# A change to a kernel

A Trainium2 kernel in raw Bass. Each change is traced through the code before it is run; then its result is given, and at the end why.

## The inputs

From the reference program:

~~~python
D_MODEL = 1024
BATCH = 1
SEQ = 512
DEPTH = 2
GRID_W = 64
CTX_LEN = 256
HEAD_DIM = 64
BRANCH_WIDTH = D_MODEL // 2
N_BRANCH = 4
NA_HEADS = BRANCH_WIDTH // HEAD_DIM
NA_KR = 8
NA_KC = 16
SW_HEADS = BRANCH_WIDTH // HEAD_DIM
SW_KV_HEADS = 2
SW_WINDOW = 128
SW_BLOCK = 128
GLA_HEADS = 4
GLA_DK = BRANCH_WIDTH // 2
GLA_DV = BRANCH_WIDTH
GLA_RANK = 16
GLA_TAU = 16.0
GLA_CHUNK = 64
HY_WIDTH = BRANCH_WIDTH
HY_CONV = 3
HY_EMB = 33
HY_FFN = 64
HY_TARGET = 1e-2
HY_FAST_PCT = 0.3
HY_SLOW_PCT = 1.5
ROPE_BASE = 10000.0
EPS = 1e-6
NEG_INF = -1e30
F32 = jnp.float32
IN_WIDTHS = (
    BRANCH_WIDTH, BRANCH_WIDTH, BRANCH_WIDTH, BRANCH_WIDTH,
    BRANCH_WIDTH, SW_KV_HEADS * HEAD_DIM, SW_KV_HEADS * HEAD_DIM, BRANCH_WIDTH,
    GLA_DK, GLA_DK, GLA_DV, GLA_RANK, GLA_RANK, BRANCH_WIDTH,
    3 * HY_WIDTH, BRANCH_WIDTH,
    N_BRANCH * D_MODEL,
)
IN_TOTAL = sum(IN_WIDTHS)
kernel_name = "hybrid_dit_parallel_mixers"
_drawn_inputs = setup_inputs
def setup_inputs(seed: int = 0) -> dict:
    key = jax.random.key(seed)
    ks = jax.random.split(key, 28)
    nrm = lambda k, shape, scale: jax.random.normal(k, shape, jnp.float32) * scale
    d = D_MODEL
    return {
        "x": nrm(ks[0], (BATCH, SEQ, d), 1.0),
        "c": nrm(ks[1], (BATCH, d), 1.0),
        "ctx": nrm(ks[2], (BATCH, CTX_LEN, d), 1.0),
        "c_ctx": nrm(ks[3], (d,), 1.0),
        "norm_w": 1.0 + nrm(ks[4], (DEPTH, d), 0.02),
        "w_mod": nrm(ks[5], (DEPTH, d, 3 * d), d ** -0.5),
        "b_mod": nrm(ks[6], (DEPTH, 3 * d), 0.01),
        "w_in": nrm(ks[7], (DEPTH, d, IN_TOTAL), d ** -0.5),
        "rpb": nrm(ks[8], (DEPTH, NA_HEADS, 2 * NA_KR - 1, 2 * NA_KC - 1), 0.5),
        "sink": nrm(ks[9], (DEPTH, SW_HEADS), 0.5),
        "w_alpha_up": nrm(ks[10], (DEPTH, 2, GLA_RANK, GLA_DK), GLA_RANK ** -0.5),
        "b_alpha": nrm(ks[11], (DEPTH, 2, GLA_DK), 0.1),
        "gla_norm_w": 1.0 + nrm(ks[12], (DEPTH, GLA_DV // GLA_HEADS), 0.02),
        "conv_w": nrm(ks[13], (DEPTH, HY_CONV, 3 * HY_WIDTH), HY_CONV ** -0.5),
        "conv_b": nrm(ks[14], (DEPTH, 3 * HY_WIDTH), 0.01),
        "filt_w1": nrm(ks[15], (DEPTH, HY_EMB, HY_FFN), HY_EMB ** -0.5),
        "filt_b1": nrm(ks[16], (DEPTH, HY_FFN), 0.1),
        "filt_w2": nrm(ks[17], (DEPTH, HY_FFN, HY_FFN), HY_FFN ** -0.5),
        "filt_b2": nrm(ks[18], (DEPTH, HY_FFN), 0.1),
        "filt_w3": nrm(ks[19], (DEPTH, HY_FFN, HY_FFN), HY_FFN ** -0.5),
        "filt_b3": nrm(ks[20], (DEPTH, HY_FFN), 0.1),
        "filt_freq": 1.0 + nrm(ks[21], (DEPTH, HY_FFN), 0.02),
        "filt_wout": nrm(ks[22], (DEPTH, HY_FFN, 2 * HY_WIDTH), HY_FFN ** -0.5),
        "filt_bias": nrm(ks[23], (DEPTH, HY_WIDTH), 0.5),
        "w_branch": nrm(ks[24], (DEPTH, N_BRANCH, BRANCH_WIDTH, d), BRANCH_WIDTH ** -0.5),
        "w_out": nrm(ks[25], (DEPTH, d, d), d ** -0.5),
        "final_norm_w": 1.0 + nrm(ks[26], (d,), 0.02),
    }
def setup_inputs(seed=0):
    import zlib
    import numpy as np
    out = dict(_drawn_inputs(seed))
    spreads = {}
    factors = {'b_mod': 2.842,
     'sink': 8.0,
     'b_alpha': 2.767,
     'gla_norm_w': 7.987,
     'conv_b': 22.799,
     'filt_freq': 8.0,
     'final_norm_w': 8.388,
     'rpb': 5.449}
    for name, (base, spread) in spreads.items():
        noise = np.random.default_rng([zlib.crc32(name.encode()), seed]).standard_normal(out[name].shape)
        drawn = base * np.exp(spread * noise) if base else spread * noise
        out[name] = __import__('jax').numpy.asarray(drawn.astype(out[name].dtype))
    for name, factor in factors.items():
        out[name] = (out[name] * factor).astype(out[name].dtype)
    return out
~~~

## The kernel

This version passes the check below. Parts that the changes do not touch are left out, as marked.

~~~python
import math
from contextlib import ExitStack
import numpy as np
import concourse.bass as bass
from concourse import mybir
F32 = mybir.dt.float32
F32R = mybir.dt.float32r
BF16 = mybir.dt.bfloat16
I32 = mybir.dt.int32
ALU = mybir.AluOpType
ACT = mybir.ActivationFunctionType
AX = mybir.AxisListType.X
D_MODEL, SEQ, CTX, DEPTH = 1024, 512, 256, 2
T = SEQ + CTX
# ... lines 15 to 30 left out
TILES = {
    "D": [("u", i, UH + 128 * i, False) for i in range(12)] + [("gd", i, GH + 128 * i, False) for i in range(4)],
# ... lines 33 to 37 left out
    "B": [("kb", 0, KB, True), ("vb", 0, VB, True)] + [("qb", i, QB, False) for i in range(4)]
         + [("gb", i, GB + 128 * i, False) for i in range(4)],
}
MIXERS = ("D", "C", "A", "B")
BRANCH = {"A": 0, "B": 1, "C": 2, "D": 3}
MOD_TILES = 3 * KT
BRANCH_TILES = 6
MOD_AT = {"start": [(0, m) for m in range(2 * KT)],
          "norm0": [(0, m) for m in range(2 * KT, 2 * KT + 5)],
          "Dc": [(0, m) for m in range(2 * KT + 5, MOD_TILES)] + [(1, m) for m in range(20)],
          "norm1": [(1, m) for m in range(20, MOD_TILES)]}
HYENA_MODS = (MOD_AT["Dc"][:6], MOD_AT["Dc"][15:], [])
FILTER_MODS = MOD_AT["Dc"][6:15]
MOD_PLACES = ("start", "norm0", "Dc", "norm1")
MOD_NO = {lm: n for n, lm in enumerate(lm for p in MOD_PLACES for lm in MOD_AT[p])}
def mods(place):
    return [("mod",) + lm for lm in MOD_AT[place]]
def tile_order():
    order = mods("start")
    for L in range(DEPTH):
        order += mods(f"norm{L}")
        for b in MIXERS:
            for i, ti in enumerate(TILES[b]):
                order.append(("proj", L) + ti[:2])
                if (L, b, i) == (0, "C", 1):
                    order += mods("Dc")
# ... lines 64 to 74 left out
Y_AT = {"D": 0, "C": 3072, "A": 6144, "B": 9216}
KSPEC, FWD, INV, FWD_C, INV_C = 3072, 7168, 9216, 11264, 12288
# ... lines 77 to 82 left out
BQ, BK, BV, BROPE, BTMP = 12288, 15360, 16128, 16896, 17920
VT_AT = {"C": GAT, "A": AP_, "B": BTMP + 3072}
# ... lines 85 to 88 left out
FHF, FHB, FDEC = ZSPEC, ZSPEC + 2048, HV
# ... lines 90 to 93 left out
MOD_COL = {"start": 3 * 512, "norm0": 2 * 512, "Dc": T, "norm1": 6 * 512}
NORM_COL = 4 * 512
VALUES = ("va", "vb", "vg")
# ... lines 97 to 99 left out
def build(nc, wstream, xT, params, zembT, filt_w, filt_wout, decay, dft, dft_c, idft, idft_c,
          bias, rope, rot, alpha_w, masks_f, masks_b, masks_u, x_mid, v_mid, out):
    with ExitStack() as ctx:
# ... lines 103 to 119 left out
        rotm = sb("rotm", [128, 128])
# ... lines 121 to 123 left out
        mod = sb("mod", [128, DEPTH, MOD_TILES, 2])
# ... lines 125 to 129 left out
        pf = ctx.enter_context(nc.psum_tensor("psum", [128, 8 * 512], F32))
        def at(off, *shape):
            n = int(np.prod(shape))
            v = ar[:, off:off + n]
            if len(shape) == 1:
                return v
            names = "abcd"[:len(shape)]
            return v.rearrange(f"p ({' '.join(names)}) -> p {' '.join(names)}",
                               **{k: s for k, s in zip(names, shape)})
# ... lines 139 to 151 left out
        mod_tr = sem("mod_tr")
        mod_done = sem("mod_done")
# ... lines 154 to 157 left out
        v_done = sem("v_done")
# ... lines 159 to 164 left out
        tile_ready = sem("tile_ready")
        drained = [sem("drained0"), sem("drained1")]
# ... lines 167 to 188 left out
        hy_inv = sem("hy_inv")
# ... lines 190 to 215 left out
        rope_in = sem("rope_in")
        rope_rot = sem("rope_rot")
        rope_done = sem("rope_done")
# ... lines 219 to 242 left out
                eng.wait_ge(mg_unit, MG(key[1]) + 4 * key[2] + key[3] + 1)
            else:
                eng.wait_ge(tile_ready, tile_no[key[1:]] + 1)
        def next_split(key, ahead=2):
            n = SPLIT_NO[key] + ahead
            return n if n < len(SPLITS) else None
        def value_no(L, what, i):
            return 9 * L + {"vg": 0, "va": 4, "vb": 8}[what] + i
        def width(L, needed):
            return T if L < DEPTH - 1 or needed else SEQ
        def pair(t):
            return (t % 2) * 1024
# ... lines 255 to 261 stand in the diff
            eng.drain().then_inc(phase_done, 1)
        def barrier(eng, n):
            arrive(eng)
            eng.wait_ge(phase_done, 4 * n)
        def filter_steps(nt):
            return 4 + 3 * nt
        def dec_at(run):
            return at(FWD_C if run == 2 else FDEC, 4, 512)
        def spectrum_pair(nt, i):
            first = i if 2 * i < nt else nt // 2 + i
            return first, first + nt // 2
        def early_parts(eng, L, part):
            for what, i, _, _ in TILES["C"][:2]:
# ... lines 275 to 278 left out
        def units(mixer, L):
            nq = 4 + (2 if L < DEPTH - 1 else 0)
# ... lines 281 to 291 left out
        for L in range(DEPTH):
            for b in ("A", "B"):
# ... lines 294 to 297 left out
        hy_runs = [(0, False), (0, True), (1, False)]
        HYN = {False: dict(nt=4, t0=0, n=SEQ), True: dict(nt=2, t0=4, n=CTX)}
        HYT = [HYN[is_c]["nt"] for _, is_c in hy_runs]
# ... lines 301 to 338 left out
        def _(pool):
# ... lines 340 to 349 left out
            def spectrum_products(L):
# ... lines 351 to 354 left out
                for j in (1, 3):
                    zc, zn, kc, kn = zs[:, j, :], zs[:, 4 + j, :], ks[:, j, :], ks[:, 4 + j, :]
                    for out, a, b, op in ((t1, zn, kn, ALU.mult), (t2, zn, kc, ALU.mult), (zn, zc, kn, ALU.mult),
                                          (zn, zn, t2, ALU.add), (zc, zc, kc, ALU.mult), (zc, zc, t1, ALU.subtract)):
# ... lines 359 to 363 left out
            pool.dma_start(at(FW_C, 192)[0:64, :], filt_w[0]).then_inc(ctx_in, 16)
            pool.dma_start(at(X_AT, KT, T), xT).then_inc(x_in, 16)
            for dst, src in ((rotm[:, :], rot), (ident_b[:, :], masks_b[:, 0:128]),
                             (bmask[:, :, :], masks_b[:, 128:384].rearrange("p (a b) -> p a b", a=2)),
                             (cmask[:, :, :], masks_b[:, 384:384 + 2 * T].rearrange("p (a b) -> p a b", a=2)),
                             (umask[:, :, :], masks_u.rearrange("p (a b) -> p a b", a=2))):
                pool.dma_start(dst, src).then_inc(mask_in, 16)
            for L in range(DEPTH):
                last = L == DEPTH - 1
                if L == 0:
                    barrier(pool, PH(L, "filter"))
                    pool.wait_ge(norm_ps, 1)
# ... lines 376 to 386 stand in the diff
                pool.wait_ge(v_done, value_no(L, "va", 3) + 1)
                pool.dma_start(v_mid[L].rearrange("(t p) c -> p t c", p=128), at(AV, 6, 512)[:, 0:4, :]).then_inc(v_out, 16)
                pool.wait_ge(v_out, 16 * (L + 1))
                rows = v_mid[L].rearrange("(r c) f -> r c f", c=GRID_W)
                for j, c0 in enumerate(NATTEN_COL0):
                    for k in range(2):
                        for r in range(4):
                            pool.dma_start(at(AVB[j], 2, 512)[32 * r:32 * r + 32, k, :],
                                           rows[4 * k + r, c0:c0 + 32, :]).then_inc(vblk_in, 16)
                for j in range(2, 4):
                    pool.wait_ge(at_max, unit0[L, "A"] + 8 * (j - 1))
                    pool.dma_start(at(ABIAS + 2048 * (j % 2), 8, 256), bias[L, j]).then_inc(bias_in[j % 2], 16)
                pool.wait_ge(at_o, unit0[L, "A"] + len(units("A", L)))
                pool.dma_start(at(BROPE, 2, 512), rope).then_inc(rope_in, 16)
                pool.wait_ge(at_y, last_at_y(L, "B"))
# ... lines 402 to 414 left out
        def _(pe):
            def mod_tile(L, m, place):
                key = ("mod", L, m)
                j = MOD_AT[place].index((L, m))
                if j == 0 and MOD_PLACES.index(place) >= 2:
                    pe.wait_ge(mod_done, MOD_PLACES.index(place))
# ... lines 421 to 434 left out
            def split_product(out, w, src, k, first, last):
                pe.matmul(out, w_hi[:, w, k, :], h_hi[:, k, src], start=first, stop=False)
                pe.matmul(out, w_hi[:, w, k, :], h_lo[:, k, src], start=False, stop=False)
                return pe.matmul(out, w_lo[:, w, k, :], h_hi[:, k, src], start=False, stop=last)
            def transpose_values(L, mixer, what, i):
                n = value_no(L, what, i)
                wait_tile(pe, L, what, i)
                if n:
                    pe.wait_ge(v_done, n)
# ... lines 444 to 447 left out
            def project(L, mixer, tiles):
                turned = None
                for n in tiles:
# ... lines 451 to 456 left out
                    for c0, c1 in ((0, SEQ), (SEQ, width(L, need))):
                        if c1 == c0:
                            continue
                        for k in range(KT):
                            if n == 0 and mixer == "D" and c0 == 0:
                                pe.wait_ge(h_ready, 2 * KT * L + k + 1)
                            mm = split_product(pf[:, pair(t) + c0:pair(t) + c1], SPLIT_NO[key] % 2, slice(c0, c1), k,
                                               k == 0, k == KT - 1)
                    mm.then_inc(tile_ready, 1)
                    if mixer == "A" and n == 0:
                        gla_squares(L, 1)
                    if mixer == "A" and n == 1:
                        pe.wait_ge(gl_rd, 4 * (L + 1))
# ... lines 470 to 475 stand in the diff
                        pe.wait_ge(mod_done, MOD_PLACES.index(f"norm{L}") + 1)
                    if (L, mixer) == (1, "D"):
                        filter_step(HYN[False], 2, n)
            def filter_step(c, run, step):
                nt, n = c["nt"], c["n"]
                base_d, base_a = FD(run), FA(run)
                h3, wo = at(FH0, 512)[0:64, :], at(FWO, 1024)[0:64, :]
                if step < 3:
                    k = step
                    ze, w123 = at(FZE_C if run == 1 else FZE, 512 if run != 1 else CTX), at(FW_C if run == 1 else FW, 3, 64)
                    src = (ze[0:33, 0:n], at(FH0, 512)[0:64, 0:n], at(FH1, 512)[0:64, 0:n])[k]
                    w = w123[0:33, 0, :] if k == 0 else w123[0:64, k, :]
# ... lines 488 to 493 left out
                    pe.matmul(pf[0:64, 2048:2048 + n], w, src, start=True, stop=True).then_inc(filt_pe, 1)
# ... lines 495 to 509 left out
                else:
                    i, p = divmod(step - 4 - nt, 2)
                    if (i, p) == (0, 0):
                        pe.wait_ge(filt_dve, base_d + 3 + 2 * nt + 2)
                        pe.wait_ge(*((fwd_in, 16 * (hy_runs[run][0] + 1)) if nt == 4 else (dftc_in, 32)))
# ... lines 515 to 518 left out
                    src = hs if 2 * i < nt else hd
# ... lines 520 to 523 left out
                    for t in range(nt // 2):
                        mm = pe.matmul(pf[:, 512 * (5 + p):512 * (6 + p)], fwd[:, p * nt // 2 + t, 128 * i:128 * i + 128],
                                       src[:, p * nt // 2 + t, :], start=(t == 0), stop=(t == nt // 2 - 1))
# ... lines 527 to 533 left out
            def hyena(run):
                L, is_c = hy_runs[run]
# ... lines 536 to 543 left out
                if not is_c:
                    for j in range(6 if L < DEPTH - 1 else 4):
# ... lines 546 to 553 left out
                    pe.wait_ge(hy_ztok, ZT(L) + (6 if L < DEPTH - 1 else 4))
# ... lines 555 to 564 left out
                for lm in HYENA_MODS[run]:
                    mod_tile(*lm, "Dc")
# ... lines 567 to 569 left out
                for cc in range(4):
# ... lines 571 to 574 left out
                    for p in range(2):
                        for j in range(nt):
                            src = at(KSPEC, 8, 512)[:, j if j < lt else nt + j - lt, f] if p == 0 else \
                                zs[:, lt + j if j < lt else nt + j, f]
                            mm = pe.matmul(pf[:, col + p * n // 2:col + (p + 1) * n // 2], src, inv[:, p * nt + j, :],
                                           start=(j == 0), stop=(j == nt - 1))
                    mm.then_inc(hy_inv, 1)
            def gla_alpha(L, hp, d):
                N = 2 * L + hp
                lr = at(LR, T)
                if (hp, d) == (0, 0):
                    wait_tile(pe, L, "lr", 0)
                    pe.wait_ge(aw_in, 16 * (L + 1))
                    pe.wait_ge(hy_out, 4 * len([r for r in hy_runs if r[0] <= L]))
                elif d == 0:
                    pe.wait_ge(v_done, value_no(L, "vg", 3) + 1)
# ... lines 591 to 613 left out
            def gla(L):
# ... lines 615 to 624 left out
                for hp in range(2):
# ... lines 626 to 656 left out
                        pe.wait_ge(gl_atc, 4 * N + 2 * e + 2)
                        pe.wait_ge(gl_state, 2 * N + 2)
                        for tt in range(nto):
                            o = pf[:, base + 128 * tt:base + 128 * tt + 128]
                            pe.matmul(o, v[:, tt, vc], A[:, e, 0, 128 * tt:128 * tt + 128], start=True, stop=False)
                            pe.matmul(o, v[:, tt, vc], A[:, e, 1, 128 * tt:128 * tt + 128], start=False, stop=False)
                            for p in range(2):
                                for d in range(2):
                                    mm = pe.matmul(o[:, 64 * p:64 * p + 64], S[rows, d, state_slot(d, 2 * tt + p), :],
                                                   E[rows, d, 0, 128 * tt + 64 * p:128 * tt + 64 * p + 64],
                                                   start=False, stop=(p == 1 and d == 1))
                        mm.then_inc(gl_o, 1)
# ... lines 669 to 682 stand in the diff
                v_ = at(AV, 6, 512) if A else at(BV, 6, 128)
                pt_at = APT if A else BTMP + 1280
                us = units(mixer, L)
                u0 = unit0[L, mixer]
                wait_tile(pe, L, "ga" if A else "gb", 3)
                wait_tile(pe, L, "ga" if A else "gb", 2)
                pe.wait_ge(v_done, value_no(L, "va" if A else "vb", 3 if A else 0) + 1)
                if not A:
                    pe.wait_ge(rope_done, 5 * (L + 1))
                    pe.wait_ge(at_y, last_at_y(L, "A"))
                def scores(n):
                    q, i, p = us[n]
# ... lines 695 to 718 left out
                def transposes(n):
                    q, i, p = us[n]
                    P = at((AP_ if A else BTMP) + 640 * p, 640)
                    pe.wait_ge(at_p, u0 + n + 1)
                    if n >= 2:
                        pe.wait_ge(at_ptc[p], (u0 + n) // 2)
                    nb = len(key_blocks(mixer, q))
                    for c in range(min(nb, 4)):
                        mm = pe.transpose(pf[:, 2048 + 512 * p + 128 * c:2048 + 512 * p + 128 * c + 128],
                                          P[:, 128 * c:128 * c + 128], ident[:, :])
                    if nb == 5:
                        pe.wait_ge(at_y, qt0[L, mixer] + turned[0])
                        pe.wait_ge(at_ptc[1 - p], (u0 + n + 1) // 2)
                        mm = pe.transpose(pf[:, 3072:3200], P[:, 512:640], ident[:, :])
                    mm.then_inc(at_pt, 1)
# ... lines 734 to 754 left out
                        for p in range(2):
                            pe.wait_ge(at_ptc[p], (u0 + n) // 2 + 1)
                    turned[0] = q + 1
                    if qt0[L, mixer] + q:
                        pe.wait_ge(at_y, qt0[L, mixer] + q)
                    pe.wait_ge(at_on, qt0[L, mixer] + q + 1)
                    o = at(AO if A else BTMP + 2560, 512)
                    for f in range(4):
                        mm = pe.transpose(pf[:, 3072 + 128 * f:3072 + 128 * f + 128], o[:, 128 * f:128 * f + 128], ident[:, :])
                    mm.then_inc(at_ot, 1)
                scores(0)
                scores(1)
# ... lines 767 to 775 stand in the diff
                        turn(q - 1, n)
                    values(n)
                    values(n + 1)
                turn(us[-1][0])
            def merge(L):
                g0, s0 = POS["gate", L, 0, 0], SPLIT_NO["gate", L, 0, 0]
                last = L == DEPTH - 1
                pe.wait_ge(at_y, last_at_y(L, "B"))
                with pe.Fori(0, KT // 2) as it:
                    for v in range(8):
                        bi = v % 4
                        n = g0 + gate_place(v)
                        nb = g0 + BRANCH_TILES * (v // 4) + (2, 5)[bi // 2]
# ... lines 789 to 791 left out
                        src = y["ABCD"[bi]]
                        for c0, c1 in ((0, SEQ), (SEQ, T)):
                            if last and c0:
                                continue
                            for k in range(4):
                                mm = pe.matmul(pf[:, 2048 * (v % 2) + 1024 + c0:2048 * (v % 2) + 1024 + c1],
                                               slot_br[:, nb % SLOTS, bi % 2, k, :], src[:, k, c0:c1],
# ... lines 799 to 824 left out
            for step in range(filter_steps(4)):
                filter_step(HYN[False], 0, step)
                if step == 0:
                    pe.wait_ge(csil_ready, 1)
                    pe.wait_ge(const_in, 16)
                mod_tile(*MOD_AT["start"][step], "start")
            barrier(pe, PH(0, "filter"))
            for L in range(DEPTH):
                norm(L)
                for lm in MOD_AT[f"norm{L}"]:
                    mod_tile(*lm, f"norm{L}")
                if L == 0:
# ... lines 837 to 856 stand in the diff
            mm = pe.matmul(pf[:, NORM_COL:NORM_COL + SEQ], ones[:, :], at(NSQ_AT[DEPTH][0], T)[:, 0:SEQ], start=True, stop=True)
            mm.then_inc(norm_ps, 1)
        @block.scalar
        def _(act):
            def high_part(n):
                key = SPLITS[n]
                act.wait_ge(ring_full[slot(key)], 16 * turns(key))
                act.activation(w_hi[:, n % 2], slot_tile[:, slot(key)], ACT.Copy).then_inc(split_hi, 1)
            def drain_tile(L, name, i, need, dst, func, scale=1.0, rows=128):
                t = tile_no[L, name, i]
                w = width(L, need)
                act.wait_ge(tile_ready, t + 1)
                src = pf[0:rows, pair(t):pair(t) + w]
                act.activation(dst, src, func, scale=scale).then_inc(drained[t % 2], 1)
            def drain(L, mixer):
                for n, (what, i, _, need) in enumerate(TILES[mixer]):
# ... lines 873 to 888 left out
                    elif what in VALUES:
                        drain_tile(L, what, i, need, at(VT_AT[mixer] + T * (value_no(L, what, i) % 2), T), ACT.Copy)
# ... lines 891 to 900 left out
                    else:
                        off = {"ka": AK, "qb": BQ, "kb": BK, "qg": GQ, "kg": GK}[what]
                        drain_tile(L, what, i, need, at(off + T * i, T)[:, 0:w], ACT.Copy,
                                   scale=HD ** -0.5 if what[0] == "q" else 1.0)
                    if (L, mixer) == (1, "D"):
# ... lines 906 to 913 left out
            def filter_step(c, run, step):
# ... lines 915 to 920 left out
                elif step == 3 + nt:
                    act.wait_ge(filt_dve, bd + 3 + 2 * nt)
                    for j in range(2 * nt):
                        if j >= 2:
                            act.wait_ge(filt_pe, FP(run) + 3 + 2 * nt + j - 1)
                        src = at(FHF if j % 2 == 0 else FHB, 4, 512)[:, j // 2, :]
                        act.activation(at(FABS + 512 * (j % 2), 512), src, ACT.Abs).then_inc(filt_act, 1)
            def square(n, k):
                w = T if n < DEPTH else SEQ
# ... lines 930 to 941 left out
            def hyena(run):
                L, is_c = hy_runs[run]
                c = HYN[is_c]
                if not is_c:
                    for j in range(6 if L < DEPTH - 1 else 4):
# ... lines 947 to 1002 left out
            def attention(L, mixer):
# ... lines 1004 to 1020 left out
                def copies(n):
                    q, i, p = us[n]
                    nb = len(key_blocks(mixer, q))
                    act.wait_ge(at_pt, u0 + n + 1)
                    if n >= 2:
                        act.wait_ge(at_o, u0 + n - 1)
                    PT = at(pt_at + 640 * p, 640)
                    w = 128 * min(nb, 4)
                    ins = act.activation(PT[:, 0:w], pf[:, 2048 + 512 * p:2048 + 512 * p + w], ACT.Copy)
                    if nb == 5:
                        ins = act.activation(PT[:, 512:640], pf[:, 3072:3200], ACT.Copy)
                    ins.then_inc(at_ptc[1], 1)
# ... lines 1033 to 1041 stand in the diff
                        q = us[n][0]
                        act.wait_ge(at_sum, QB(L) + q + 1)
                        act.activation(stat[:, q % 2, 3, :], stat[:, q % 2, 3, :], ACT.Exp).then_inc(at_sink, 1)
            def merge(L):
                w = width(L, False)
                g0, s0 = POS["gate", L, 0, 0], SPLIT_NO["gate", L, 0, 0]
                with act.Fori(0, KT // 2) as it:
                    for v in range(8):
                        act.wait_ge(mg_unit, 8 * it + (MG(L) + v + 1))
                        act.wait_ge(mg_prod, 8 * it + (MG(L) + v + 1))
                        act.activation(at(MGATE + T * (v % 2), T)[:, 0:w], pf[:, 2048 * (v % 2):2048 * (v % 2) + w],
                                       ACT.Sigmoid).then_inc(mg_gate, 1)
# ... lines 1054 to 1070 left out
                filter_step(HYN[False], 0, step)
                if step == 8:
                    act.wait_ge(x_in, 16)
                if step >= 8:
                    square(0, step - 8)
            barrier(act, PH(0, "filter"))
            for L in range(DEPTH):
                norm(L, at(X_AT, KT, T))
                if L == 0:
                    high_part(0)
                    high_part(1)
                drain(L, "D")
# ... lines 1083 to 1095 stand in the diff
                attention(L, "A")
                drain(L, "B")
                attention(L, "B")
                merge(L)
            act.wait_ge(norm_ms, DEPTH + 1)
            act.activation(at(MGATE, SEQ), at(MGATE, SEQ), ACT.Sqrt).then_inc(norm_rt, 1)
        @block.vector
        def _(dve):
            chain = [0]
            def link(ins):
                chain[0] += 1
                ins.then_inc(dve_chain, 1)
                dve.wait_ge(dve_chain, chain[0])
            def filter_step(c, run, step):
# ... lines 1110 to 1113 left out
                if step < 3:
# ... lines 1115 to 1119 left out
                    link(dve.tensor_scalar(t, pf[0:64, 2048:2048 + n], par[0:64, P_B1 + k:P_B1 + k + 1],
                                           par[0:64, P_FREQ:P_FREQ + 1], ALU.add, ALU.mult))
                    link(dve.tensor_scalar(r, t, 1.0 / (2.0 * math.pi), ROUND, ALU.mult, ALU.add))
                    link(dve.tensor_scalar(r, r, ROUND, None, ALU.subtract))
                    link(dve.scalar_tensor_tensor(t, r, -TWO_PI_HI, t, ALU.mult, ALU.add))
                    link(dve.scalar_tensor_tensor(t, r, -TWO_PI_LO, t, ALU.mult, ALU.add))
# ... lines 1126 to 1137 left out
                elif step == 3 + nt:
                    dve.wait_ge(filt_act, ba + 3 + 2 * nt)
                    dve.wait_ge(filt_dve, FD(run) + 3 + 2 * nt)
                    dve.tensor_tensor(dec[:, 0:nt, :], hf[:, 0:nt, :], hb[:, 0:nt, :], ALU.add).then_inc(filt_dve, 1)
                    dve.wait_ge(filt_dve, FD(run) + 3 + 2 * nt + 1)
                    dve.tensor_tensor(hb[:, 0:nt, :], hf[:, 0:nt, :], hb[:, 0:nt, :], ALU.subtract).then_inc(filt_dve, 1)
                else:
# ... lines 1145 to 1160 left out
                    else:
                        dve.tensor_tensor(tmp, pf[:, 3072:3584], rl, ALU.mult).then_inc(filt_dve, 1)
                        dve.wait_ge(filt_dve, done + 1)
                        link(dve.tensor_tensor(ks[:, low, :], tmp, ks[:, high, :], ALU.add))
# ... lines 1165 to 1178 left out
            def mod_products(L, m):
                key, n = ("mod", L, m), MOD_NO[L, m]
                place = [p for p in MOD_PLACES if (L, m) in MOD_AT[p]][0]
                j = MOD_AT[place].index((L, m))
# ... lines 1183 to 1187 left out
            def modulation(place):
                dve.wait_ge(mod_tr, MOD_NO[MOD_AT[place][-1]] + 1)
                for L in range(DEPTH):
                    ms = [m for l, m in MOD_AT[place] if l == L]
                    if ms:
                        c0 = MOD_COL[place] + 128 + 2 * MOD_AT[place].index((L, ms[0]))
                        ins = dve.tensor_copy(mod[:, L, ms[0]:ms[-1] + 1, :],
                                              pf[:, c0:c0 + 2 * len(ms)].rearrange("p (m c) -> p m c", c=2))
                ins.then_inc(mod_done, 1)
                dve.wait_ge(mod_done, MOD_PLACES.index(place) + 1)
            def add_bias(L, m0, m1):
                for c in range(2):
                    link(dve.tensor_tensor(mod[:, L, m0:m1, c], mod[:, L, m0:m1, c], par[:, P_BMOD + m0:P_BMOD + m1], ALU.add))
            def add_square(n, k):
                w = T if n < DEPTH else SEQ
# ... lines 1203 to 1206 left out
                dve.tensor_tensor(total, total, at(NSQ_AT[n][1 + k % 2], T)[:, 0:w], ALU.add).then_inc(norm_sum, 1)
            def norm(L, x):
# ... lines 1209 to 1212 left out
                for c in range(2):
                    link(dve.scalar_tensor_tensor(nscale[:, :, c], mod[:, L, KT:2 * KT, c], 1.0, par[:, P_NORM:P_NORM + KT],
                                                  ALU.add, ALU.mult))
                dve.wait_ge(norm_ps, L + 1)
                link(dve.tensor_scalar(rstd, pf[:, NORM_COL:NORM_COL + T], 1.0 / D_MODEL, EPS, ALU.mult, ALU.add))
# ... lines 1218 to 1229 left out
                for k in range(KT):
                    dve.wait_ge(h_high, 2 * KT * L + k + 1)
                    for c, (c0, c1) in enumerate(((0, SEQ), (SEQ, T))):
                        ins = dve.scalar_tensor_tensor(h_lo[:, k, c0:c1], x[:, k, c0:c1], mod[:, L, k, c:c + 1],
                                                       h_hi[:, k, c0:c1].bitcast(F32), ALU.add, ALU.subtract)
# ... lines 1235 to 1246 left out
            def conv(L, i):
                segs = ((0, SEQ), (SEQ, T))[:2 if L < DEPTH - 1 else 1]
                t = tile_no[L, "u", i]
                dst = (at(HX0, 4, T), at(HZ, 4, T), at(HV, 4, T))[i // 4][:, i % 4, :]
                src = pf[:, pair(t):pair(t) + T]
                dve.wait_ge(conv_ready, 12 * L + i + 1)
                for c0, c1 in segs:
                    ins = dve.scalar_tensor_tensor(dst[:, c0 + 1:c1], src[:, c0:c1 - 1], par[:, P_CW + i:P_CW + i + 1],
                                                   dst[:, c0 + 1:c1], ALU.mult, ALU.add)
                link(ins)
                for c0, c1 in segs:
                    ins = dve.scalar_tensor_tensor(dst[:, c0:c1 - 1], src[:, c0 + 1:c1], par[:, P_CW + 24 + i:P_CW + 25 + i],
                                                   dst[:, c0:c1 - 1], ALU.mult, ALU.add)
                ins.then_inc(drained[t % 2], 1)
            def project(L, mixer):
                tiles = TILES[mixer]
                w = width(L, False)
                def values(what, i):
                    n = value_no(L, what, i)
                    dst = {"vg": at(GV, 6, 512), "va": at(AV, 6, 512), "vb": at(BV, 6, 128)}[what]
                    dve.wait_ge(v_tr, n + 1)
                    dve.tensor_copy(dst[:, :, 128 * i:128 * i + 128], pf[:, 2048:2048 + T].rearrange("p (t f) -> p t f", f=128))\
                        .then_inc(v_done, 1)
                for j, (what, i, _, _) in enumerate(tiles):
# ... lines 1271 to 1281 left out
                    if j and tiles[j - 1][0] in VALUES:
                        values(*tiles[j - 1][:2])
                    if (L, mixer) == (1, "D"):
                        filter_step(HYN[False], 2, j)
                    if mixer == "C":
                        if j in ALPHA_AT:
                            gla_z(L, *ALPHA_AT[j])
                        if j in (4, 5):
                            gla_cum(L, 0, j - 4)
                        if j == 11:
                            dve.memset(at(GAT, 2, 2, T), 0.0)
                            link(dve.memset(at(GS, 2, 12, 128)[:, :, 0, :], 0.0))
# ... lines 1294 to 1299 stand in the diff
                            gla_mean(L, 1, 1)
                        else:
                            (gla_inverse if j < 3 else gla_finish)(L, 1, (j - 1) % 2)
                            if j == 3:
                                gla_finish(L, 1, 1)
            def hyena(run):
                L, is_c = hy_runs[run]
                c = HYN[is_c]
                nt, n, c0 = c["nt"], c["n"], 128 * c["t0"]
                ks, zs = at(KSPEC, 8, 512), at(ZSPEC, 8, 512)
                t1, t2 = at(HTMP, 512), at(HTMP + 512, 512)
                lt = nt // 2
# ... lines 1312 to 1314 left out
                for i in range(nt):
# ... lines 1316 to 1319 left out
                    link(dve.tensor_tensor(zs[:, low, :], odd, zs[:, high, :], ALU.add))
# ... lines 1321 to 1339 left out
                for j in range(0, nt, lt):
# ... lines 1341 to 1346 left out
                    dve.tensor_tensor(zn, zn, t2, ALU.add)
# ... lines 1348 to 1352 left out
                for count, i in enumerate((0, 2, 1, 3) if nt == 4 else (0, 1)):
# ... lines 1354 to 1356 left out
                    ops = (ALU.add, ALU.subtract) if 2 * i < nt else (ALU.subtract, ALU.add)
# ... lines 1358 to 1369 left out
                for cc in range(4):
                    dve.wait_ge(hy_inv, 4 * run + cc + 1)
                    zz, xx, yy = z[:, cc, c0:c0 + n], x0[:, cc, c0:c0 + n], y["D"][:, cc, c0:c0 + n]
                    by_parity = zz.rearrange("f (r p) -> f p r", p=2)
                    dve.scalar_tensor_tensor(by_parity, by_parity, par[:, P_FB + cc:P_FB + cc + 1],
                                             pf[:, 512 * (4 + cc % 2):512 * (4 + cc % 2) + n].rearrange("f (p r) -> f p r", p=2),
                                             ALU.mult, ALU.add)\
# ... lines 1377 to 1380 left out
            def gla_z(L, hp, d):
                dve.wait_ge(gl_alpha, 4 * L + 2 * hp + d + 1)
                dve.tensor_scalar(at(GL + 1536 * d, T), pf[:, 2048:2048 + T],
                                  par[:, P_BA + 2 * d + hp:P_BA + 2 * d + hp + 1], None, ALU.add).then_inc(gl_z, 1)
            def gla_cum(L, hp, d):
# ... lines 1386 to 1389 left out
                if d == 0:
                    dve.tensor_tensor_scan(lb, cmask[:, 0, :], zb, 0.0, ALU.mult, ALU.add).then_inc(gl_cum, 1)
                else:
                    dve.tensor_tensor_scan(lb[:, ::-1], cmask[:, 1, ::-1], zb[:, ::-1], 0.0, ALU.mult, ALU.add)\
# ... lines 1394 to 1411 left out
            def gla_mean(L, hp, e):
                oc, base = width(L, False), 2048 + 1024 * e
                dve.wait_ge(gl_ss, 4 * L + 2 * hp + e + 1)
                dve.tensor_scalar(at(GSQ[e], T)[:, 0:oc], pf[:, base:base + oc], 1.0 / 128, EPS, ALU.mult, ALU.add)\
# ... lines 1416 to 1426 left out
            def gla(L):
# ... lines 1428 to 1432 left out
                for hp in range(2):
# ... lines 1434 to 1437 left out
                    for d in range(2):
                        dve.wait_ge(gl_kv, 2 * N + d + 1)
                        base = 2048 if d == 0 else 0
                        for s in range(11):
                            n = chunk_at(d, s)
                            kv = pf[:, base + 1024 * (n % 2) + 128 * (n // 2):base + 1024 * (n % 2) + 128 * (n // 2) + 128]
                            ins = dve.scalar_tensor_tensor(S[:, d, s + 1, :], S[:, d, s, :], gend[:, d, n:n + 1], kv,
                                                           ALU.mult, ALU.add)
# ... lines 1446 to 1452 left out
                            dve.copy_predicated(A[:, e, d, 0:oc].rearrange("p (t i) -> p t i", i=128),
                                                umask[:, d:d + 1, :].to_broadcast([128, oc // 128, 128]),
                                                pf[:, base:base + oc].rearrange("p (t i) -> p t i", i=128)).then_inc(gl_atc, 1)
                    if hp == 0:
                        gla_cum(L, 1, 0)
                        gla_cum(L, 1, 1)
                        for d in range(2):
                            gla_rest_keys(L, 1, d)
                        for e in range(2):
                            gla_mean(L, 0, e)
                    else:
                        for e in range(2):
# ... lines 1465 to 1481 stand in the diff
                u0 = unit0[L, mixer]
                pt_at = APT if A else BTMP + 1280
                o_at = AO if A else BTMP + 2560
                def maxima(n):
                    q, i, p = us[n]
                    hh = head(mixer, i, p)
                    w = 128 * len(key_blocks(mixer, q))
                    s = pf[:, 1024 * p:1024 * p + w]
                    dve.wait_ge(at_s, u0 + n + 1)
                    if A and q < 4:
                        if i == 0 and p == 0:
                            dve.wait_ge(bias_in[q % 2], 16 * (2 * L + q // 2 + 1))
                        dve.tensor_reduce(rmx[:, 0:1], s[:, 256:512], AX, ALU.max)
                        link(dve.tensor_tensor_reduce(s[:, 0:256], s[:, 0:256], at(ABIAS + 2048 * (q % 2), 8, 256)[:, hh, :],
                                                      1.0, -3e38, ALU.add, ALU.max, rmx[:, 1:2]))
# ... lines 1497 to 1502 left out
                def copies(n):
                    q, i, p = us[n]
                    nb = len(key_blocks(mixer, q))
                    dve.wait_ge(at_pt, u0 + n + 1)
                    if n >= 2:
                        dve.wait_ge(at_o, u0 + n - 1)
                    PT = at(pt_at + 640 * p, 640)
                    w = 128 * min(nb, 4)
                    ins = dve.tensor_copy(PT[:, 0:w], pf[:, 2048 + 512 * p:2048 + 512 * p + w])
                    if nb == 5:
                        ins = dve.tensor_copy(PT[:, 512:640], pf[:, 3072:3200])
                    ins.then_inc(at_ptc[0], 1)
                def finish(q, n):
                    st = stat[:, q % 2, :, :]
                    if not A:
                        dve.tensor_tensor(st[:, 3, :], par[:, P_SINK:P_SINK + 8], st[:, 0, :], ALU.add).then_inc(at_sum, 1)
                        dve.wait_ge(at_sink, QB(L) + q + 1)
                        dve.wait_ge(at_p, u0 + n + 2)
                        link(dve.tensor_tensor(st[:, 1, :], st[:, 1, :], st[:, 3, :], ALU.add))
# ... lines 1522 to 1541 left out
                for n in range(0, len(us), 2):
                    q = us[n][0]
                    copies(n)
# ... lines 1545 to 1552 left out
            def merge(L):
                w = width(L, False)
                last = L == DEPTH - 1
                acc = at(MACC, KT, T)
                g0, s0 = POS["gate", L, 0, 0], SPLIT_NO["gate", L, 0, 0]
                with dve.Fori(0, KT // 2) as it:
                    for v in range(8):
# ... lines 1560 to 1562 left out
                        src = pf[:, 2048 * (v % 2) + 1024:2048 * (v % 2) + 1024 + w]
                        gate = at(MGATE + T * (v % 2), T)[:, 0:w]
                        if v % 4 == 0:
                            dve.tensor_tensor(dst, gate, src, ALU.mult).then_inc(mg_prod, 1)
                        else:
                            dve.tensor_tensor(prod, gate, src, ALU.mult).then_inc(mg_prod, 1)
                            dve.wait_ge(mg_prod, 8 * it + (MG(L) + v + 3))
                            dve.tensor_tensor(dst, dst, prod, ALU.add).then_inc(mg_sum, 1)
# ... lines 1571 to 1581 left out
                for m in range(KT):
# ... lines 1583 to 1586 left out
                    for c, (c0, c1) in enumerate(((0, SEQ), (SEQ, w))):
                        if c1 > c0:
                            ins = dve.scalar_tensor_tensor(x[:, m, c0:c1], pf[:, pair(t) + c0:pair(t) + c1],
                                                           mod[:, L, 2 * KT + m, c:c + 1], x[:, m, c0:c1], ALU.mult, ALU.add)
# ... lines 1591 to 1598 left out
                filter_step(HYN[False], 0, step)
                mod_products(*MOD_AT["start"][step])
                if step > 8:
                    add_square(0, step - 8)
            barrier(dve, PH(0, "filter"))
            for L in range(DEPTH):
                if L:
                    dve.wait_ge(par_in, 16 * L)
                norm(L, at(X_AT, KT, T))
                if L == 0:
                    dve.wait_ge(mask_in, 16 * 5)
                project(L, "D")
# ... lines 1611 to 1617 stand in the diff
                        if step < len(FILTER_MODS):
                            mod_products(*FILTER_MODS[step])
                    hyena(2 * L + 1)
# ... lines 1621 to 1633 stand in the diff
            dve.wait_ge(norm_ps, DEPTH + 1)
            link(dve.tensor_scalar(r, pf[:, NORM_COL:NORM_COL + SEQ], 1.0 / D_MODEL, EPS, ALU.mult, ALU.add))
            dve.reciprocal(r, r).then_inc(norm_ms, 1)
            dve.wait_ge(norm_rt, DEPTH + 1)
            for k in range(KT):
                dve.scalar_tensor_tensor(at(MACC, KT, T)[:, k, 0:SEQ], at(X_AT, KT, T)[:, k, 0:SEQ], par[:, P_FIN + k:P_FIN + k + 1], r,
                                         ALU.mult, ALU.mult).then_inc(res_done, 1)
def weight_stream(w_mod, w_in, w_branch, w_out):
    def tile(w, c0, n=128):
        t = np.zeros((128, KT, 128), np.float32)
        t[:, :, :n] = w[:, c0:c0 + n].reshape(KT, 128, n).transpose(1, 0, 2)
        return t
    start = {(ti[0], ti[1]): ti[2] for b in MIXERS for ti in TILES[b]}
    def weights(kind, L, a, b=None):
# ... lines 1648 to 1659 left out
        if a == "qb":
# ... lines 1661 to 1721 left out
def kernel(**inputs):
# ... lines 1723 to 1748 left out
    fw = np.zeros((DEPTH, 64, 192), np.float32)
    fw[:, :33, 0:64], fw[:, :, 64:128], fw[:, :, 128:192] = a["filt_w1"], a["filt_w2"], a["filt_w3"]
    alpha = np.zeros((DEPTH, 32, 512), np.float32)
    alpha[:, 0:16, 0:256], alpha[:, 16:32, 256:512] = a["w_alpha_up"][:, 0], a["w_alpha_up"][:, 1]
    xT = np.concatenate([a["x"][0], a["ctx"][0]], 0).T.reshape(KT, 128, T).transpose(1, 0, 2)
    arrays = {
        "wstream": weight_stream(a["w_mod"], a["w_in"], a["w_branch"], a["w_out"]),
        "xT": xT,
        "params": np.stack([parameter_table(L, a) for L in range(DEPTH)]),
# ... lines 1758 to 1762 left out
        "bias": np.stack([natten_bias(a["rpb"][L]) for L in range(DEPTH)]),
# ... lines 1764 to 1777 left out
    args.append(nc.dram_tensor("v_mid", [DEPTH, SEQ, 512], F32, kind="Internal").ap())
# ... lines 1779 to 1782 left out
~~~

## The check

Each version is built for the chip and then run in the instruction-level simulator with its race detector on. The run must end, and the outputs must be finite and agree with the reference within bounds. A version can fail by a data race, a semaphore race, a deadlock, NaN or inf, wrong values, a read of memory that it has not written, or a refusal by the build. The simulator fills memory that was never written with NaN and refuses most reads of bytes that still belong to an earlier tile. The race detector takes semaphore waits and drains, with what follows from them, as order. Queue order serves between TensorE's matmuls and transposes, except in the row-tile case below; on another engine it does not order a compute instruction's write after an earlier compute instruction's read, whatever the distance. It also counts as data races, when nothing orders them, two engines on one PSUM bank and 32-partition quadrant, reads included; two matmuls from different row tiles of one tiling mode into one bank and quadrant; and two Pool instructions in which different Q7 cores both read or both write the same 16 partitions, the cores being counted from each operand's start partition. A wait on an engine's compute instruction covers its earlier compute instructions. Most reads of SBUF or PSUM bytes last written under another tensor's name are refused, padding included.

## Change 1, to the kernel above

~~~diff
--- before.py
+++ after.py
@@ -255,7 +255,7 @@
         def wait_tile(eng, L, name, i):
             t = tile_no[L, name, i]
             eng.wait_ge(drained[t % 2], t // 2 + 1)
-        phase_list = [(0, "filter")] + [(L, name) for L in range(DEPTH) for name in ("D", "Dc") if name != "Dc" or L < DEPTH - 1]
+        phase_list = [(0, "filter"), (0, "D")]
         def PH(L, name):
             return phase_list.index((L, name)) + 1
         def arrive(eng):
@@ -376,11 +376,11 @@
                     pool.dma_start(at(FWD_C, 2, 256), dft_c).then_inc(dftc_in, 16)
                     pool.dma_start(at(INV_C, 4, 128), idft_c).then_inc(dftc_in, 16)
                 spectrum_products(L)
-                barrier(pool, PH(L, "D"))
+                if L == 0:
+                    barrier(pool, PH(L, "D"))
                 if not last:
                     pool.dma_start(at(FWO, 1024)[0:64, :], filt_wout[L]).then_inc(filt_in, 16)
                     pool.dma_start(at(FDEC, 4, 512)[:, 0:2, :], decay[:, 4:6, :]).then_inc(dec_in, 16)
-                    barrier(pool, PH(L, "Dc"))
                 pool.wait_ge(gl_fin, 4 * (L + 1))
                 for j in range(2):
                     pool.dma_start(at(ABIAS + 2048 * j, 8, 256), bias[L, j]).then_inc(bias_in[j], 16)
@@ -470,6 +470,8 @@
                     if turned:
                         transpose_values(L, mixer, *turned)
                     turned = (what, i) if what in VALUES else None
+                    if mixer == "B" and n >= 5:
+                        rotary(L, n - 5)
                     if mixer == "C" and n in ALPHA_AT:
                         gla_alpha(L, *ALPHA_AT[n])
                     if (mixer, n) == ("D", 0):
@@ -669,14 +671,14 @@
                     if hp == 0:
                         gla_squares(L, 0)
                         gla_turn(L, 1)
-            def rotary(L):
-                for i in range(5):
-                    wait_tile(pe, L, *(("qb", i) if i < 4 else ("kb", 0)))
-                    if i >= 2:
-                        pe.wait_ge(rope_done, 5 * L + i - 1)
-                    src = at(BQ, 4, T)[:, i, 0:SEQ] if i < 4 else at(BK, T)[:, 0:SEQ]
-                    pe.matmul(pf[:, 512 * (4 + i % 2):512 * (5 + i % 2)], rotm[:, :], src, start=True, stop=True)\
-                        .then_inc(rope_rot, 1)
+            def rotary(L, i):
+                wait_tile(pe, L, *(("qb", i) if i < 4 else ("kb", 0)))
+                if i == 0:
+                    pe.wait_ge(v_done, value_no(L, "vb", 0) + 1)
+                if i >= 2:
+                    pe.wait_ge(rope_done, 5 * L + i - 1)
+                src = at(BQ, 4, T)[:, i, 0:SEQ] if i < 4 else at(BK, T)[:, 0:SEQ]
+                pe.matmul(pf[:, 512 * (4 + i % 2):512 * (5 + i % 2)], rotm[:, :], src, start=True, stop=True).then_inc(rope_rot, 1)
             def attention(L, mixer):
                 A = mixer == "A"
                 q_, k_ = (at(AQ, 4, T), at(AK, 4, T)) if A else (at(BQ, 4, T), at(BK, 1, T))
@@ -767,9 +769,9 @@
                 for n in range(0, len(us), 2):
                     q = us[n][0]
                     transposes(n)
+                    transposes(n + 1)
                     if n + 2 < len(us):
                         scores(n + 2)
-                    transposes(n + 1)
                     if n + 3 < len(us):
                         scores(n + 3)
                     if n % 8 == 0 and q:
@@ -837,20 +839,19 @@
                     pe.wait_ge(mask_in, 16 * 5)
                 project(L, "D", range(16))
                 hyena(2 * L)
-                arrive(pe)
+                if L == 0:
+                    arrive(pe)
                 if L < DEPTH - 1:
                     for step in range(filter_steps(2)):
                         filter_step(HYN[True], 1, step)
                         if step < len(FILTER_MODS):
                             mod_tile(*FILTER_MODS[step], "Dc")
                     hyena(2 * L + 1)
-                    arrive(pe)
                 project(L, "C", range(2, 13))
                 gla(L)
                 project(L, "A", range(16))
                 attention(L, "A")
                 project(L, "B", range(10))
-                rotary(L)
                 attention(L, "B")
                 merge(L)
             pe.wait_ge(norm_sum, (KT - 1) * (DEPTH + 1))
@@ -1033,9 +1034,9 @@
                 exps(0)
                 exps(1)
                 for n in range(0, len(us), 2):
+                    copies(n + 1)
                     if n + 2 < len(us):
                         exps(n + 2)
-                    copies(n + 1)
                     if n + 3 < len(us):
                         exps(n + 3)
                     if mixer == "B" and n % 8 == 6:
@@ -1083,13 +1084,14 @@
                 hyena(2 * L)
                 if L == DEPTH - 1:
                     early_parts(act, L, high_part)
-                barrier(act, PH(L, "D"))
+                else:
+                    barrier(act, PH(L, "D"))
                 if L < DEPTH - 1:
                     for step in range(filter_steps(2)):
                         filter_step(HYN[True], 1, step)
                     hyena(2 * L + 1)
                     early_parts(act, L, high_part)
-                    barrier(act, PH(L, "Dc"))
+                act.wait_ge(hy_inv, 4 * len([r for r in hy_runs if r[0] <= L]))
                 drain(L, "C")
                 gla(L)
                 drain(L, "A")
@@ -1294,6 +1296,8 @@
                         if j in (8, 9):
                             gla_rest_keys(L, 0, j - 8)
                             gla_queries(L, 0, j - 8)
+                    if mixer == "B" and j >= 5:
+                        rotary(L, j - 5)
                     if mixer == "A" and j < 4:
                         if j == 0:
                             gla_mean(L, 1, 0)
@@ -1465,17 +1469,17 @@
                             gla_inverse(L, 0, e)
                         for e in range(2):
                             gla_finish(L, 0, e)
-            def rotary(L):
+            def rotary(L, i):
                 cs = at(BROPE, 2, 512)
                 t = at(BTMP, 512)
-                dve.wait_ge(rope_in, 16 * (L + 1))
-                for i in range(5):
-                    x = at(BQ, 4, T)[:, i, 0:SEQ] if i < 4 else at(BK, T)[:, 0:SEQ]
-                    dve.wait_ge(rope_rot, 5 * L + i + 1)
-                    dve.tensor_tensor(t, pf[:, 512 * (4 + i % 2):512 * (5 + i % 2)], cs[:, 1, :], ALU.mult)
-                    link(dve.tensor_tensor(x, x, cs[:, 0, :], ALU.mult))
-                    dve.tensor_tensor(x, x, t, ALU.add).then_inc(rope_done, 1)
-                    dve.wait_ge(rope_done, 5 * L + i + 1)
+                if i == 0:
+                    dve.wait_ge(rope_in, 16 * (L + 1))
+                x = at(BQ, 4, T)[:, i, 0:SEQ] if i < 4 else at(BK, T)[:, 0:SEQ]
+                dve.wait_ge(rope_rot, 5 * L + i + 1)
+                dve.tensor_tensor(t, pf[:, 512 * (4 + i % 2):512 * (5 + i % 2)], cs[:, 1, :], ALU.mult)
+                link(dve.tensor_tensor(x, x, cs[:, 0, :], ALU.mult))
+                dve.tensor_tensor(x, x, t, ALU.add).then_inc(rope_done, 1)
+                dve.wait_ge(rope_done, 5 * L + i + 1)
             def attention(L, mixer):
                 A = mixer == "A"
                 us = units(mixer, L)
@@ -1611,7 +1615,8 @@
                 hyena(2 * L)
                 if L == DEPTH - 1:
                     early_parts(dve, L, low_part)
-                barrier(dve, PH(L, "D"))
+                else:
+                    barrier(dve, PH(L, "D"))
                 if L < DEPTH - 1:
                     for step in range(filter_steps(2)):
                         filter_step(HYN[True], 1, step)
@@ -1621,13 +1626,11 @@
                     modulation("Dc")
                     add_bias(0, 2 * KT, MOD_TILES)
                     early_parts(dve, L, low_part)
-                    barrier(dve, PH(L, "Dc"))
                 project(L, "C")
                 gla(L)
                 project(L, "A")
                 attention(L, "A")
                 project(L, "B")
-                rotary(L)
                 attention(L, "B")
                 merge(L)
             r = at(MGATE, SEQ)
~~~

### Trace

1. The hunks, in order.
- a. `phase_list` shrinks to `(0,"filter")`, `(0,"D")`; `phase_done` targets are 4 and 8.
- b. Pool keeps the "D" barrier only for L=0 and drops "Dc".
- c. PE `project` calls `rotary(L, n - 5)` for mixer B, n=5..9: banks 4/5, `rope_rot`.
- d. PE `rotary` is per index, with a new `v_done` wait at i=0.
- e. PE attention: `transposes(n + 1)` moves before `scores(n + 2)`.
- f. PE `arrive` only at L=0; the "Dc" arrive and the `rotary(L)` call go.
- g. ScalarE attention: `copies(n + 1)` moves before `exps(n + 2)`.
- h. ScalarE loses the (0,"Dc") and (1,"D") barriers and gains `wait_ge(hy_inv, ...)`.
- i. VectorE `project` calls `rotary(L, j - 5)` for B.
- j. VectorE `rotary` is per index: BTMP, BROPE, BQ/BK, `rope_done`.
- k. VectorE loses the same two barriers and the `rotary(L)` call.

2. Barrier counts (a, b, f, h, k). Each engine arrives at "filter" (sum 4) and at (0,"D"): PE by `arrive`, the others by `barrier`, sum 8 = `4 * PH(0,"D")`. No call asks `PH` for a removed key: the `else` branch runs only at L=0. The counts match.

3. PE rotary indices (c, d). B tiles: n=0 kb, 1 vb, 2..5 qb0..3, 6..9 gb0..3. At n=5, `rotary(L,0)` waits for qb0 (tile 2); n=6, 7, 8 need tiles 3, 4, 5; n=9 gives i=4, kb. Each was issued earlier on PE, so ScalarE can drain it. Five increments of `rope_rot` and `rope_done` per layer remain, matching `5 * (L + 1)` in attention.

4. Banks 4/5 during project B. Projections use `pair(t)` = 0 or 1024, width up to 768: banks 0 to 3. `values` reads `pf[:, 2048:2048 + T]`, banks 4 and 5, at j=2. Can the i=0 matmul overwrite that? `pe.wait_ge(v_done, value_no(L, "vb", 0) + 1)` is 9 for L=0 and 18 for L=1, raised by that copy. i=1 follows in PE order; i=2 waits `rope_done` ≥ 5L+1, i=4 waits 5L+3, each after the bank's last reader. Attention A's use of these banks ended before the vb transposes. Closed by the `v_done` line.

5. VectorE rotary (i, j). `t = at(BTMP, 512)` spans 17920..18432; the B value staging starts at BTMP+3072 = 20992, disjoint. BROPE is covered by `rope_in`, which Pool raises after `at_o` of A, with no dependence on project B. `x` is rewritten after `rope_rot`, which follows the drain and the PE read. Cycle check: PE at n=7 needs `rope_done` from j=5, which needs `rope_rot` from n=5; the j=5 body before it (lines 1271 to 1281) is left out. PE dependencies run two tiles back, so the printed lines form no cycle. Whether BTMP's earlier users in attention A are finished: VectorE has run all of attention A, and `rope_rot` follows PE's A work.

6. Attention reorder (e, g). PE order becomes T(n), T(n+1), S(n+2), S(n+3); ScalarE becomes C(n+1), E(n+2), E(n+3). T(n+1) waits `at_p` ≥ u0+n+2, from E(n+1) of the previous trip (or the prologue for n=0). With five key blocks, T(n+1) (p=1) waits `at_ptc[0]` ≥ (u0+n+2)//2, from VectorE `copies(n)`, which needs only T(n) and `at_o` ≥ u0+n−1 from the previous trip's values. C(n+1) waits `at_pt` ≥ u0+n+2 and `at_o` ≥ u0+n, both issued. For n=0, u0=0: `at_p` 2, `at_pt` 2. E(n+2) overwrites P0; its waits are left out, and C(n+1)'s `at_pt` wait now precedes it, which only adds order. No deadlock arises here.

7. What the removed barriers covered. Before, ScalarE's `drain(L, "C")` started only after all four engines had drained their hyena work. Now the single added line is `act.wait_ge(hy_inv, 4 * ...)`: 8 for L=0 (runs 0, 1), 12 for L=1. `hy_inv` is raised by PE's inverse matmuls, so it covers PE's reads of KSPEC, `zs` and `inv`. It says nothing of the end of VectorE's last hyena loop.

8. That loop. For each cc VectorE waits `hy_inv` ≥ 4·run+cc+1 and then reads and writes `z[:, cc, ...]`, reads `x0`, writes `y["D"]`, and reads banks 4/5. The cc=3 trip starts on the same value, 8 or 12, that releases ScalarE. So ScalarE's first C drains may run beside it. Do the C destinations (GQ, GK, LR, staging at GAT) share arena with HZ or HX0? The arena is reused per phase, but those offsets are on lines left out.

9. Indirect order to ScalarE. A C drain waits `tile_ready`, from PE's `project(L, "C", range(2, 13))`. PE needs split weights; `early_parts(dve, L, low_part)` for `TILES["C"][:2]` comes after VectorE's `hyena` in its queue, and a wait on an engine's compute instruction covers its earlier compute instructions. If PE's tile waits for that low part, PE and then ScalarE are ordered after VectorE's hyena. But PE starts at index 2, and tiles 0 and 1 are projected on omitted lines (FILTER/hyena region), so their `tile_ready` may already be raised. The wait lines 451 to 456 are left out. Tile 2's low part comes from VectorE at or after `early_parts`, so tiles from 2 on inherit the order; for tiles 0 and 1 only `hy_inv` is printed. That is the purpose of hunk h, guarding the PE-read regions.

10. PE in project C. `gla_alpha` at `(hp, d) == (0, 0)` waits `hy_out` ≥ 4·runs before writing banks 4/5, which closes the conflict with step 8's PSUM reads. `modulation("Dc")` reads `pf` at MOD_COL = T = 768, columns 896..950, bank 1. A C tile with `pair(t)` = 0 and width 768 writes banks 0 and 1. It follows VectorE's later low parts if step 9 holds; a ScalarE drain of an early tile 0 or 1 at pair 0 reads columns 0..768, bank 1 included, and only `hy_inv` ≥ 8 precedes it. VectorE's `modulation` copy comes after its hyena loop, so later than `hy_inv` = 8, and no printed line orders it with that drain. Two consecutive tiles use both pairs, so one sits at pair 0; its width depends on the omitted `need` flag, and at L=0 `width` returns T regardless. Correction to check: the `order` list holds tiles 0, 1 of C before `mods("Dc")`, so they are projected before the Dc mods. The Trainium skill's page "PSUM — Partial Sum Buffer" states that a ScalarE read with a VectorE read on one bank and quadrant collides, disjoint columns included. The "Dc" barrier separated `modulation` from `drain(0, "C")`; whether that drain still handles tiles 0 and 1 is on lines 873 to 888, left out.

11. Pool at L=1 goes from `spectrum_products` to `wait_ge(gl_fin, 8)`, which lies after all D work; its next DMAs are ordered.

12. Weighing. Rotary and attention reorders close; no count deadlocks. The exposed place is the start of phase C, where one PE-side wait replaces two four-engine drains, and ScalarE's first drains have no printed order against VectorE's hyena tail and `modulation` read of bank 1. The forecast is a data race there, with a pass possible if the omitted split waits supply the order.

Verdict before the run: it fails with a data race (chance of passing: 45 in 100).

### Result

The version failed with a data race.

~~~text
PsumBankConflict: PSUM bank conflict (core 0): DVE READ(psum) and the earlier Activation READ(psum) both use PSUM bank 1, partitions 0-31, and nothing orders them: the earlier instruction is Activation instruction #93 and engine DVE is only synchronized with Activation instructions through #90.
Prior Instruction I-10918 : ACT Activation wait:S[tile_ready]>=17 out=[dt.float32@arena_set+6144:[[27904, 32], [1, 768]]] in=[dt.float32@psum_set:[[4096, 32], [1, 768]], 0, 1, 0] func=ActivationFunctionType.Copy  update:S[drained0]++1
Current Instruction I-13310 : DVE TensorCopy wait:S[mod_tr]>=44 out=[dt.float32@mod_set+42:[[96, 128], [1, 6]]] in=[dt.float32@psum_set+896:[[4096, 128], [1, 6]]] 
~~~

## Trying a fix

Step 10 found it: Activation #93 (`tile_ready`>=17, the first C drain) and DVE's `modulation("Dc")` (`mod_tr`>=44, column 896) both read bank 1. ScalarE must wait for `mod_done` 3 before `drain(0, "C")`. Step 8's reads of banks 4/5 get the same cure, `hy_out`, which also serves layer 1.

~~~diff
--- before.py
+++ after.py
@@ -1093,4 +1093,7 @@
                     early_parts(act, L, high_part)
                 act.wait_ge(hy_inv, 4 * len([r for r in hy_runs if r[0] <= L]))
+                act.wait_ge(hy_out, 4 * len([r for r in hy_runs if r[0] <= L]))
+                if L < DEPTH - 1:
+                    act.wait_ge(mod_done, MOD_PLACES.index("Dc") + 1)
                 drain(L, "C")
                 gla(L)
~~~

`mod_done` reaches 3 only with the "Dc" copies, so #93 follows them and VectorE's earlier hyena work. The 44 tiles counted by `mod_tr` and the high parts precede the wait, so no cycle shows; PE already waits for the same `hy_out` counts. Likely VectorE raises `hy_out`, on a left-out line. A fault in the early rotary or the attention reorder may still be hidden, but their printed counts close, so a pass is more likely than not. Chance of passing: 73 in 100.

The patched version passed the check.

The run confirms the `mod_done` order as a cure in the simulator; the patched version was not run on a chip. At L=0 that wait already follows VectorE's `hyena`, so for VectorE's tail `hy_out` is extra there. At L=1 no run showed it needed: that VectorE raises it is a guess at left-out lines, as the forecast's "Likely" admits. At L=0 ScalarE's first C drains lose their overlap with VectorE's hyena tail and "Dc" modulation.

## Why change 1 failed

The rule comes from the Trainium skill's page "PSUM — Partial Sum Buffer": two engines on one bank × quadrant collide, read against read included.

Before the change, the (0,"Dc") barrier protected these lines. It stood after VectorE's `modulation` and before ScalarE's drain.

On a chip an overlap would raise `PSUM_COLLISION` and can return wrong data (not run).

The trace in hindsight. Step 10 decided it. Its start column 896 recounts, but its range 896..950 does not: 23 mods × 2 columns end at 941, still in bank 1. That false upper bound does not change the conclusion. Step 10 left open whether `drain(0, "C")` handles tile 0; `tile_ready` ≥ 17 settles that it does, and "nothing orders them" settles that the omitted split waits give this pair no order. Steps 8 and 9 rested on left-out offsets and waits. Their arena suspicion was not reported.

To carry over. When a multi-engine barrier is replaced by a single semaphore wait, list the PSUM banks that each engine reads or writes on either side of it, and check that accesses of two engines to one bank × quadrant are still ordered, read against read included, even at disjoint columns.
